# A change to a kernel

A Trainium2 kernel in raw Bass. Each change is traced through the code before it is run; then its result is given, and at the end why.

## The inputs

From the reference program:

~~~python
D_MODEL = 1024
BATCH = 1
SEQ = 512
DEPTH = 2
DEC_BATCH = 8
DEC_SEQ = 1
PAST_LEN = 1024
PAGE_SIZE = 128
HEAD_DIM = 64
D_MIX = D_MODEL
SB_HEADS = D_MIX // (4 * HEAD_DIM)
RET_HEADS = D_MIX // (4 * HEAD_DIM)
NSA_HEADS = D_MIX // (2 * HEAD_DIM)
NSA_KV = NSA_HEADS // 4
NSA_REP = NSA_HEADS // NSA_KV
D_SB = SB_HEADS * HEAD_DIM
D_RET = RET_HEADS * HEAD_DIM
D_NSA = NSA_HEADS * HEAD_DIM
D_NSA_KV = NSA_KV * HEAD_DIM
D_FF = 4 * D_MODEL
ROPE_THETA = 500000.0
ROT_DIM = HEAD_DIM // 4
RET_THETA = 10000.0
RET_CHUNK = 128
Q_BLOCK = 128
BLK_CMP = 32
BLK_SEL = 64
TOP_N = 16
WINDOW = 512
FORCE_SCORE = 1.0e4
NEG = -1.0e30
EPS = 1e-6
kernel_name = 'hymba_style_sb_retention_nsa_decoder_step'
~~~

The reference program's inputs, by name, type and shape:

~~~text
x_prompt: float32 [1, 512, 1024]
x_sample: float32 [8, 1, 1024]
cache_sb_k: float32 [2, 80, 128, 4, 64]
cache_sb_v: float32 [2, 80, 128, 4, 64]
cache_cmp_k: float32 [2, 80, 128, 2, 64]
cache_cmp_v: float32 [2, 80, 128, 2, 64]
cache_slc_k: float32 [2, 80, 128, 2, 64]
cache_slc_v: float32 [2, 80, 128, 2, 64]
state_win_k: float32 [2, 8, 512, 2, 64]
state_win_v: float32 [2, 8, 512, 2, 64]
state_ret: float32 [2, 8, 4, 64, 64]
page_table: int32 [8, 8]
norm1_g: float32 [2, 1024]
w_in: float32 [2, 1024, 3096]
nsa_q_norm: float32 [2, 64]
nsa_k_norm: float32 [2, 3, 64]
cmp_pos_k: float32 [2, 32, 64]
cmp_pos_v: float32 [2, 32, 64]
cmp_w_k: float32 [2, 64, 64]
cmp_w_v: float32 [2, 64, 64]
w_out: float32 [2, 1024, 1024]
norm2_g: float32 [2, 1024]
w_up: float32 [2, 1024, 4096]
w_down: float32 [2, 4096, 1024]
~~~

## The kernel

This version passes the check below. Parts that the changes do not touch are left out, as marked.

~~~python
import math
from contextlib import ExitStack
import numpy as np
import concourse.bass as bass
from concourse import mybir
F32 = mybir.dt.float32
BF16 = mybir.dt.bfloat16
I32 = mybir.dt.int32
ALU = mybir.AluOpType
ACT = mybir.ActivationFunctionType
AXX = mybir.AxisListType.X
P = 128
# ... lines 13 to 16 left out
HD = 64
TILES = SEQ // P + 1
# ... lines 19 to 25 left out
R_Q, R_K, R_V, R_G = 768, 1024, 1280, 1536
# ... lines 27 to 31 left out
IT_WIN, IT_KW, IT_K, IT_VW, IT_V, IT_MIX, N_ITEMS = 0, 6, 7, 15, 16, 24, 42
# ... lines 33 to 37 left out
CONST_COLS = [("ident", 128), ("neg_ones", 128), ("neg_suffix", 128), ("neg_later", 128), ("ret_mask", 128),
              ("cos_r", TILES * 32), ("sin_r", TILES * 32), ("cos_n", TILES * 8), ("sin_n", TILES * 8),
              ("decay", TILES * 8), ("gam_last", 4), ("gam_one", 2), ("blk_ind", 4), ("blk_ind32", 32), ("sub_row", 1), ("grp", 64),
# ... lines 41 to 53 left out
def shape_constants():
# ... lines 55 to 73 left out
    dec = np.zeros((P, TILES, 8))
    for t in range(4):
        j = (t * P + i)[:, None]
        dec[:, t, 0:4] = np.exp(j * lg)
        dec[:, t, 4:8] = np.exp(-j * lg) / 8.0
    dec[:, 4, 0:4] = 1.0
    dec[:, 4, 4:8] = 1.0 / 8.0
    put("decay", dec)
    put("gam_last", np.broadcast_to(np.exp((SEQ - 1) * lg), (P, 4)))
# ... lines 83 to 85 left out
    put("sub_row", (i % 16)[:, None])
    put("grp", (i[:, None] // 4 == np.arange(64)[None, :] // 4))
    put("seq_ind", i[:, None] // 8 == np.arange(8)[None, :])
    put("blk_idx", np.broadcast_to(np.arange(16), (P, 16)))
# ... lines 90 to 101 left out
def rows(t):
    return P if t < 4 else NB
def cols(t):
    return slice(t * P, t * P + rows(t))
class Decoder:
    def __init__(self, nc, ctx, ins, outs, consts):
# ... lines 108 to 112 left out
        self.big = sb("big", [P, (FF // P) * TOK])
# ... lines 114 to 129 left out
        self.gates = sb("gates", [P, TILES, 24])
        self.pos8_k = sb("pos8_k", [P, 8, HD])
        self.pos8_v = sb("pos8_v", [P, 8, HD])
# ... lines 133 to 140 left out
        self.scr = sb("scr", [P, 3200])
# ... lines 142 to 148 left out
        self.spare = self.big[:, TILES * N_IN:]
# ... lines 150 to 153 left out
        self.slot_ready = [new(f"slot{s}_ready") for s in range(SLOTS)]
        self.first_ready = [new(f"slot{s}_first_ready") for s in range(SLOTS)]
        self.gathered = [[new(f"slot{s}_{kind}_gathered") for kind in ("sb", "slc")] for s in range(SLOTS)]
# ... lines 157 to 173 left out
    def sem(self, name):
        return self.free_sems.pop(0)
    def c(self, name):
        s, w = CONST_AT[name]
        return self.cst[:, s:s + w]
# ... lines 179 to 192 left out
    def slot(self, i):
        return self.ring[:, i % SLOTS, :]
    def issue_until(self, sp, l, last):
        while self.issued < min(last, N_ITEMS):
# ... lines 197 to 203 left out
            dst, a = self.slot(i), self.ins
# ... lines 205 to 226 left out
    def load_w_in(self, sp, i, lay, ready):
        c = CHUNKS[i]
        src = self.ins["w_in"][lay, :, c * 512:(c + 1) * 512].rearrange("o (k p) n -> p (o k) n", p=P)
        sp.dma_start(self.slot(i).rearrange("p (k n) -> p k n", k=KD), src).then_inc(ready, 16)
# ... lines 231 to 234 left out
    def gather(self, pool, i):
# ... lines 236 to 239 left out
        for kind, (cache, off, w) in enumerate((("sb", 0, 256), ("slc", 2048, 128))):
            src = self.ins[f"cache_{cache}_{kv}"].rearrange("l n (s i) h d -> (l n s) (i h d)", s=16)
            pool.indirect_dma_start(out=self.slot(i)[:, off:off + 8 * w], out_offset=None, in_=src,
# ... lines 243 to 270 left out
    def setup(self):
# ... lines 272 to 276 left out
        turned_of = lambda t, j: self.ps[:, 2 * (t % 2) + j, :].rearrange("p (k n) -> p k n", k=4)[:, :, 0:rows(t)]
        with nc.Block(no_gpsimd_drain=True) as block:
# ... lines 279 to 315 left out
            def _(pe):
                pe.wait_ge(first, 16)
                for t in range(TILES):
                    n = rows(t)
# ... lines 320 to 334 left out
    def finish(self):
# ... lines 336 to 338 left out
        with nc.Block(no_gpsimd_drain=True) as block:
            @block.tensor
            def _(pe):
                for t in range(TILES):
# ... lines 343 to 345 left out
                    for k in range(KD):
                        ins = pe.transpose(self.ps[0:rows(t), 2 * (t % 2) + k // 4, (k % 4) * P:(k % 4 + 1) * P],
# ... lines 348 to 350 left out
            def _(act):
                for t in range(TILES):
                    act.wait_ge(turned, t + 1)
                    act.activation(y[0:rows(t), t, 0:512], self.ps[0:rows(t), 2 * (t % 2), :], ACT.Copy
                                   ).then_inc(low, 1)
            @block.vector
            def _(dve):
                for t in range(TILES):
                    dve.wait_ge(turned, t + 1)
                    dve.tensor_copy(y[0:rows(t), t, 512:1024], self.ps[0:rows(t), 2 * (t % 2) + 1, :]
                                    ).then_inc(high, 1)
            @block.sync
            def _(sp):
                for t in range(TILES):
# ... lines 365 to 367 left out
                    sp.dma_start(dst, y[0:rows(t), t, :]).then_inc(stored, 16)
# ... lines 369 to 371 left out
        def link(instr):
            n[0] += 1
            instr.then_inc(chain, 1)
            eng.wait_ge(chain, n[0])
# ... lines 376 to 390 left out
    def project(self):
        nc, l, pj = self.nc, self.l, self.proj
        plain_mm, plain_copied = self.sem("proj_plain_mm"), self.sem("proj_plain_copied")
        m_a, m_b, m_c, m_e, m_f, m_g = (self.sem("pm_" + n) for n in ("p1", "p2", "p6", "p7", "p4", "p3"))
        n_1, n_2, n_3 = self.sem("pm_snap1"), self.sem("pm_snap2"), self.sem("pm_snap3")
        s_ready, t_ready = self.sem("pm_sums"), self.sem("pm_x_sums")
        e11, e21, e12, e22 = (self.sem("pm_" + n) for n in ("c11", "c21", "c12", "c22"))
        back_done, out_ready = self.sem("proj_turned_back"), self.sem("proj_out")
        tail_mm, tail_read = self.sem("proj_tail_mm"), self.sem("proj_tail_copied")
# ... lines 400 to 413 stand in the diff
        n1_v, n1_rt, n1_tmp = (self.scr[:, i * TOK:(i + 1) * TOK] for i in range(3))
        stage = self.scr[:, 2880:3200]
        NP = 12
        halves = (slice(0, H), slice(H, TOK))
        h0, h1 = halves
        lo, hi, LO, HI = (lambda k: 2 * k), (lambda k: 2 * k + 1), slice(0, 8, 2), slice(1, 8, 2)
        four = lambda x: x.rearrange("p (k n) -> p k n", k=4)
        x_sum = [four(self.ttf[:, 2080:3120]), four(self.ttf[:, 3120:4160]),
                 four(self.scr[:, 0:1040]), four(self.scr[:, 1040:2080])]
# ... lines 423 to 429 left out
        for c in range(6):
            self.freed[c] = ((m_f, 2 * c + 1), (s_ready, 4 * (2 * c + 1))) if c + SLOTS <= IT_KW else ()
        def weights(p):
            return self.slot(p // 2).rearrange("p (k j h n) -> p k j h n", k=KD, j=2, h=2)[:, :, p % 2]
        ms = self.stat[:, 5:75]
        msv = ms.rearrange("p (t h) -> p t h", t=TILES)
        rs = self.scr[:, 2728:2798]
        rsv = rs.rearrange("p (t h) -> p t h", t=TILES)
# ... lines 438 to 445 stand in the diff
        tk = [self.scr[:, 2464 + 48 * i:2512 + 48 * i] for i in range(4)]
        def kview(t, n):
            return pj[0:n, t, C_K:N_G].rearrange("p (c x) -> p c x", c=3)[:, :, 0:P].rearrange(
                "p c (g d) -> p c g d", g=2)
        with nc.Block(no_gpsimd_drain=True) as block:
            @block.sync
# ... lines 452 to 459 left out
            def _(pe):
                ident = self.c("ident")
                n_turns = 0
                def turn_qk():
                    nonlocal n_turns
                    t, second = divmod(n_turns, 2)
                    n = rows(t)
# ... lines 467 to 477 left out
                def turn_ret(t):
                    n = rows(t)
                    pe.wait_ge(ret_ready, t + 1)
                    if t >= 2:
                        pe.wait_ge(t_copied, 2 * TILES + t - 1)
                    for j, c0 in enumerate((R_Q, R_Q + P, R_K, R_K + P)):
# ... lines 484 to 526 left out
                def p4_p3(p):
# ... lines 528 to 532 left out
                    ins.then_inc(m_f, 1)
                    pe.wait_ge(e22, p)
                    pe.wait_ge(s_ready, 4 * p)
# ... lines 536 to 549 left out
                for p in range(1, NP):
# ... lines 551 to 558 left out
                    if p in QK_TURNS:
                        turn_qk()
                    p2(p)
                    if p in QK_TURNS:
                        turn_qk()
                    if p == TAIL_AT + 1:
# ... lines 565 to 572 left out
                    if p in QK_TURNS:
# ... lines 574 to 577 left out
                    pe.wait_ge(s_ready, 4 * p - 1)
# ... lines 579 to 590 left out
                    if p in QK_TURNS:
# ... lines 592 to 598 left out
                    if p in QK_TURNS:
# ... lines 600 to 609 left out
                    if p == TAIL_AT:
# ... lines 611 to 629 left out
            def _(act):
                n_turns = 0
                def copy_qk():
                    nonlocal n_turns
                    t, second = divmod(n_turns, 2)
                    n = rows(t)
# ... lines 636 to 643 left out
                    n_turns += 1
                def copy_ret(t):
                    n = rows(t)
                    act.wait_ge(turned, 2 * TILES + t + 1)
                    src = self.ps[:, 2 * (t % 2), :].rearrange("p (j n) -> p j n", j=4)[:, :, 0:n]
                    act.activation(self.tt[:, T_RQ:T_RQ + 4, cols(t)], src, ACT.Copy).then_inc(t_copied, 1)
# ... lines 650 to 657 stand in the diff
                        if (c == 3 and f >= 2) or (c == 4 and f < 2):
                            r0 = 2 * (f % 2)
                            dst = pj[0:n, tiles, N_Q + r0 * P:N_Q + (r0 + 2) * P].rearrange(
                                "p t (r g d) -> p t r g d", r=2, g=2)[:, :, :, g, :]
                            src = src.rearrange("p t (r d) -> p t r d", r=2)
                        else:
                            c0 = {3: R_G, 4: C_K - 2 * P}.get(c, c * 512) + f * P
# ... lines 665 to 670 left out
                def head_squares(t):
                    n = rows(t)
                    if t >= 2:
                        act.wait_ge(sq_summed, t - 1)
                    act.activation(sq_q[t % 2][0:n], pj[0:n, t, N_Q:N_Q + 512].rearrange("p (h d) -> p h d", d=HD), ACT.Square)
                    act.activation(sq_k[t % 2][0:n].rearrange("p (c g) d -> p c g d", c=3), kview(t, n), ACT.Square
# ... lines 677 to 682 stand in the diff
                    hx = slice(x * H, (x + 1) * H)
                    act.wait_ge(n1_var, x + 1)
                    act.activation(n1_rt[:, hx], n1_v[:, hx], ACT.Ln).then_inc(n1_root, 1)
                    act.wait_ge(n1_root, 2 * x + 1)
                    act.activation(n1_rt[:, hx], n1_rt[:, hx], ACT.Exp, scale=-0.5).then_inc(n1_root, 1)
                for x in range(2):
# ... lines 689 to 691 left out
                for p in range(1, NP + 1):
# ... lines 693 to 696 left out
                    if p == NORM_AT:
# ... lines 698 to 701 left out
                    if p in QK_TURNS:
# ... lines 703 to 707 left out
                    if p >= 2:
                        act.wait_ge(m_f, p - 1)
                        act.activation(fm(2 * p - 1)[:, h0], bank(p - 1, 0), ACT.Copy, scale=q_scale(p - 1)).then_inc(e21, 1)
                    if p in QK_TURNS:
                        copy_qk()
                    if p == TAIL_AT + 1:
# ... lines 714 to 718 left out
                    if p == SQUARES_AT:
                        act.wait_ge(out_ready, 12)
                        head_squares(0)
                        head_squares(1)
# ... lines 723 to 730 left out
                    take_back(2 * p - 2)
                    if p in QK_TURNS:
                        copy_qk()
                    if p == SQUARES_AT:
                        head_squares(2)
                    if p < NP:
# ... lines 737 to 743 stand in the diff
                    if p in QK_TURNS:
                        copy_qk()
                    if p == TAIL_AT:
                        act.wait_ge(tail_mm, 1)
                        act.activation(tail_fm, self.ps[:, 7, P:2 * P], ACT.Copy)
                        act.activation(pj[0:NB, 4, N_G:N_IN], self.ps[0:NB, 7, 2 * P:2 * P + 24], ACT.Copy
                                       ).then_inc(tail_read, 1)
                    if p in (POOL_FROM + 1, POOL_FROM + 3):
                        n = (p - POOL_FROM) // 2
                        act.wait_ge(c_pooled, NB * (n + 1))
                        act.activation(c_pl[:, 256 * n:256 * (n + 1)], self.ps[:, 7, P:3 * P], ACT.Copy
# ... lines 755 to 761 stand in the diff
                    copy_ret(t)
            @block.vector
            def _(dve):
                link = self.linker(dve, "proj_dve_chain")
                cosr = self.c("cos_r").rearrange("p (t x) -> p t x", t=TILES)
# ... lines 767 to 773 stand in the diff
                dve.wait_ge(self.gain_ready, 16)
                dve.tensor_scalar(self.g1[:], self.g1[:], -0.5, None, ALU.mult).then_inc(gain_halved, 1)
                dve.wait_ge(gain_halved, 1)
                for x in range(2):
                    hx = halves[x]
                    dve.wait_ge(n1_root, 2 * x + 2)
                    link(dve.tensor_tensor(n1_tmp[:, hx], n1_rt[:, hx], n1_rt[:, hx], ALU.mult))
# ... lines 781 to 791 left out
                link(dve.tensor_scalar(self.row_f[:], self.row_f[:], 16.0, self.c("sub_row"), ALU.mult, ALU.add))
# ... lines 793 to 795 left out
                def sums_123(p):
# ... lines 797 to 801 left out
                    dve.tensor_tensor(w_sum[0], w[:, LO, 1, :], w[:, HI, 1, :], ALU.add).then_inc(s_ready, 1)
                    dve.tensor_tensor(w_sum[2], w[:, LO, 0, :], w[:, LO, 1, :], ALU.subtract).then_inc(s_ready, 1)
                    dve.wait_ge(s_ready, 4 * p - 3)
                    dve.tensor_tensor(w_sum[1], w_sum[0], w[:, LO, 0, :], ALU.subtract).then_inc(s_ready, 1)
                def sum_4(p):
                    if p >= 2:
                        dve.wait_ge(m_g, p - 1)
                    dve.wait_ge(s_ready, 4 * p - 1)
                    dve.tensor_tensor(w_sum[3], weights(p)[:, HI, 0, :], w_sum[1], ALU.subtract).then_inc(s_ready, 1)
# ... lines 811 to 824 left out
                def head_sums():
                    for t in range(TILES):
                        n = rows(t)
                        dve.wait_ge(sq_made, t + 1)
                        dve.tensor_reduce(msv[0:n, t, 0:8], sq_q[t % 2][0:n], AXX, ALU.add)
                        dve.tensor_reduce(msv[0:n, t, 8:14], sq_k[t % 2][0:n], AXX, ALU.add).then_inc(sq_summed, 1)
                    dve.wait_ge(sq_summed, TILES)
# ... lines 832 to 837 left out
                def queries(t):
                    n = rows(t)
                    q = pj[0:n, t, N_Q:N_Q + 512].rearrange("p (h d) -> p h d", d=HD)
                    link(dve.tensor_tensor(q, q, rsv[0:n, t, 0:8].unsqueeze(2).broadcast_to([n, 8, HD]), ALU.mult))
                    link(dve.tensor_tensor(q, q, self.gq[0:n].unsqueeze(1).broadcast_to([n, 8, HD]), ALU.mult))
                    self.rope(dve, link, q, 8, cosn[0:n, t, :].unsqueeze(1).broadcast_to([n, 8, 8]),
# ... lines 844 to 858 stand in the diff
                    x = pj[0:n, t, R_Q:R_V].rearrange("p (h d) -> p h d", d=HD)
# ... lines 860 to 867 stand in the diff
                dve.wait_ge(t_ready, 1)
                dve.tensor_tensor(x_sum[1], x[:, HI, h1], x_sum[0], ALU.subtract).then_inc(t_ready, 1)
                sums_123(1)
                dve.tensor_tensor(x_sum[2], x[:, HI, h1], x[:, LO, h1], ALU.subtract).then_inc(t_ready, 1)
                dve.wait_ge(t_ready, 2)
                dve.tensor_tensor(x_sum[3], x[:, HI, h0], x_sum[1], ALU.subtract).then_inc(t_ready, 1)
                for p in range(1, NP + 1):
# ... lines 875 to 890 left out
                    if p == SQUARES_AT:
                        head_sums()
                    if p == NORM_AT:
                        head_roots()
                        queries(0)
                        queries(1)
                    if p == 9:
# ... lines 898 to 923 stand in the diff
                for i in range(CMP_BUFS):
                    self.gather_cmp(pool, i)
                pool.wait_ge(self.small_ready, self.n_small)
                for i in range(C_ITEMS):
                    pool.wait_ge(self.cmp_gathered[i % CMP_BUFS], 16 * (i // CMP_BUFS + 1))
                    part = self.cmp_buffer(i).rearrange("p (i g d) -> p i g d", i=8, g=2)
                    pos8 = (self.pos8_k, self.pos8_v)[i // NB]
                    pool.tensor_tensor(part, part, pos8[:].unsqueeze(2).broadcast_to([P, 8, 2, HD]), ALU.mult
# ... lines 932 to 937 left out
                for t in range(TILES):
                    n = rows(t)
                    for j in range(3):
                        kk = kview(t, n)[:, j]
                        r = rsv[0:n, t, 8 + 2 * j:10 + 2 * j].unsqueeze(2).broadcast_to([n, 2, HD])
                        link(pool.tensor_tensor(kk, kk, r, ALU.mult))
                        link(pool.tensor_tensor(kk, kk, self.gk[0:n, j].unsqueeze(1).broadcast_to([n, 2, HD]),
                                                ALU.mult))
                        self.rope(pool, link, kk, 8, cosn[0:n, t, :].unsqueeze(1).broadcast_to([n, 2, 8]),
# ... lines 947 to 952 stand in the diff
                 (stage, self.consts[:, N_KEEP:N_CONST]),
                 (self.gq[:], a["nsa_q_norm"][lay].rearrange("o d -> (o d)").partition_broadcast(P)),
                 (self.gk[:].rearrange("p c d -> p (c d)"),
                  a["nsa_k_norm"][lay].rearrange("o c d -> (o c d)").partition_broadcast(P))]
        loads += [(self.pages[16 * j:16 * (j + 1), :],
                   a["page_table"].rearrange("b j -> j b")[j].partition_broadcast(16)) for j in range(NPAGE)]
        for pos, pos8, phi, wp, wf in ((self.pos_k, self.pos8_k, self.phi_k, "cmp_pos_k", "cmp_w_k"),
                                       (self.pos_v, self.pos8_v, self.phi_v, "cmp_pos_v", "cmp_w_v")):
# ... lines 961 to 977 left out
        o, l, pj = self.outs, self.l, self.proj
# ... lines 979 to 988 left out
    def stick_breaking_and_retention(self):
        nc, pj, o, a = self.nc, self.proj, self.outs, self.ins
        lay = bass.ds(self.l, 1)
        kv_mm, kv_read, st_ready = (self.sem(s) for s in ("ret_kv_mm", "ret_kv_summed", "ret_state"))
        s_ready, masked, pv_done, o_taken = (self.sem(s) for s in ("ret_inner", "ret_masked", "ret_pv", "ret_out_read"))
# ... lines 994 to 1004 left out
        slot = self.slot(IT_K + 1)
        lbuf = [self.xt[:, 0:PACKED], self.xt[:, PACKED:2 * PACKED]]
        ebuf = [self.xt[:, 2 * PACKED:3 * PACKED], self.scr[:, 0:PACKED]]
        ibuf = [self.scr[:, PACKED + x * 512:PACKED + (x + 1) * 512] for x in range(2)]
        kv_sum = self.scr[:, 2304:2816]
        sb_z = [self.psf[:, 0:PACKED], self.psf[:, 1536:1536 + PACKED]]
        sq = slot[:, 2048:3072].rearrange("p (h d) -> p h d", d=HD)
        state = slot[:, 3648:3776]
        mu, var, r, tmp = (self.small[:, 16 * i:16 * i + 16] for i in range(4))
        st = slot[:, 0:1024].rearrange("p (b x e) -> p b x e", b=NB, x=2)
        v_rows = slot[:, 1024:2048]
        vb = v_rows.rearrange("p (b x e) -> p b x e", b=NB, x=2)
        osb = slot[0:32, 3584:3648]
        orow = slot[0:NB, 3072:3328]
        s_sq = slot[0:NB, 3328:3584]
# ... lines 1020 to 1024 left out
        kw = self.spare[:, 0:1024].rearrange("p (i n) -> p i n", i=8)
        pl = self.spare[:, 1024:1056]
        self.k_diag = self.scr[:, 2912:2944]
        vcmp = self.scr[0:16, 3072:3200]
        repeat = self.spare[0:16, 512:640]
        self.v_diag = self.spare[:, 0:512]
        with nc.Block(no_gpsimd_drain=True) as block:
            @block.tensor
            def _(pe):
# ... lines 1034 to 1043 left out
                def key_values():
                    for t in range(4):
                        for h in range(4):
                            ins = pe.matmul(self.ps[(h % 2) * HD:(h % 2 + 1) * HD, 7,
                                                    t * P + (h // 2) * HD:t * P + (h // 2 + 1) * HD],
                                            pj[:, t, R_K + h * HD:R_K + (h + 1) * HD],
                                            pj[:, t, R_V + h * HD:R_V + (h + 1) * HD], start=True, stop=True,
                                            skip_group_check=True)
                    ins.then_inc(kv_mm, 1)
                def ret_scores(h):
# ... lines 1054 to 1059 left out
                    ins.then_inc(s_ready, 1)
                def ret_products(h):
                    p0, x = (h % 2) * HD, h // 2
                    pe.wait_ge(masked, h + 1)
                    for t in range(4):
                        out = self.ps[:, 7, t * HD:(t + 1) * HD]
                        ins = pe.matmul(out, ibuf[h % 2][:, t * P:(t + 1) * P], pj[:, t, R_V + h * HD:R_V + (h + 1) * HD],
# ... lines 1067 to 1193 left out
            def _(dve):
# ... lines 1195 to 1210 left out
                def mask_inner(h):
                    dve.wait_ge(s_ready, h + 1)
                    dve.tensor_tensor(ibuf[h % 2].rearrange("p (t n) -> p t n", t=4),
                                      self.ps[:, 7, :].rearrange("p (t n) -> p t n", t=4),
                                      self.c("ret_mask").unsqueeze(1).broadcast_to([P, 4, P]), ALU.mult).then_inc(masked, 1)
# ... lines 1216 to 1222 left out
                def sample_states():
                    dve.wait_ge(v_read, 48)
                    kt = self.tt[:, T_RK:T_RK + 2, SEQ:TOK].rearrange("p x b -> p b x").unsqueeze(3).broadcast_to(
# ... lines 1226 to 1248 left out
                dve.tensor_copy(repeat.rearrange("p (h j) -> p h j", h=8),
                                self.c("ident")[0:16, 0:16].unsqueeze(1).broadcast_to([16, 8, 16]))
# ... lines 1251 to 1253 left out
                dve.tensor_tensor(
                    self.v_diag.rearrange("p (r g d) -> p g r d", g=2, r=4),
                    self.ps[:, 6, 2 * P:3 * P].rearrange("p (g d) -> p g d", g=2).unsqueeze(2).broadcast_to([P, 2, 4, HD]),
                    self.c("own_row").rearrange("p (g r) -> p g r", g=2).unsqueeze(3).broadcast_to([P, 2, 4, HD]),
# ... lines 1258 to 1262 left out
                for half in range(2):
                    p = slice(half * HD, (half + 1) * HD)
                    ins = dve.tensor_tensor(state[p].rearrange("p (x e) -> p x e", x=2),
                                            kv_sum[p, 3 * P:4 * P].rearrange("p (x e) -> p x e", x=2),
                                            self.c("gam_last")[p, half:4:2].unsqueeze(2).broadcast_to([HD, 2, HD]), ALU.mult)
# ... lines 1268 to 1277 left out
                xc = pj[:, 0:4, R_Q:R_Q + 256].rearrange("p t (h d) -> p t h d", h=4)
                xg = pj[:, 0:4, R_Q:R_Q + 256]
                dve.wait_ge(mu_done, 4)
                link(dve.tensor_scalar(mu, mu, 1.0 / HD, None, ALU.mult))
                link(dve.tensor_tensor(xc, th(sq), mu.rearrange("p (t h) -> p t h", t=4).unsqueeze(3).broadcast_to(
# ... lines 1283 to 1286 left out
                link(dve.tensor_tensor(xg, xg, pj[:, 0:4, R_G:R_G + 256], ALU.mult))
# ... lines 1288 to 1292 left out
                link(dve.tensor_tensor(ov, ov, s_mu.unsqueeze(2).broadcast_to([NB, 4, HD]), ALU.subtract))
# ... lines 1294 to 1296 left out
                link(dve.tensor_tensor(orow, orow, pj[0:NB, 4, R_G:R_G + 256], ALU.mult))
                dve.wait_ge(root, 2)
                self.refine_rsqrt(dve, link, r, var, tmp)
                link(dve.tensor_tensor(xc, xc, r.rearrange("p (t h) -> p t h", t=4).unsqueeze(3).broadcast_to(
# ... lines 1301 to 1303 left out
                link(dve.tensor_tensor(pj[0:NB, 4, R_Q:R_Q + 256].rearrange("p (h d) -> p h d", h=4), ov,
                                       s_r.unsqueeze(2).broadcast_to([NB, 4, HD]), ALU.mult))
            @block.sync
            def _(sp):
                for s in self.even + self.first_ready + [self.gain_ready, self.small_ready]:
                    sp.sem_clear(s)
                sp.dma_start(s_v, pj[0:NB, 4, R_V:R_V + 256]).then_inc(v_stored, 16)
                sp.dma_start(s_g, self.gates[0:NB, 4, :]).then_inc(v_stored, 16)
# ... lines 1312 to 1320 left out
                with nc.allow_non_contiguous_dma("sample gates"):
# ... lines 1322 to 1343 left out
            def _(pool):
                for i in range(8):
                    kv, t = divmod(i, 4)
                    src = pj[:, t, (C_K, C_V)[kv]:(C_K, C_V)[kv] + P].rearrange("p (g d) -> p g d", g=2)
                    pos = (self.pos_k, self.pos_v)[kv][:].unsqueeze(1).broadcast_to([P, 2, HD])
# ... lines 1349 to 1395 left out
    def prompt_sparse(self):
        pj = self.proj
# ... lines 1398 to 1401 left out
        quad = lambda rows, c0: pj[:, rows, c0:c0 + 512].rearrange("p t (b x) -> p t b x", b=2)
# ... lines 1403 to 1408 left out
        own_gates = self.gates[:].rearrange("p t (h c) -> p t h c", c=3)
# ... lines 1410 to 1419 left out
        slot = lambda u, g: (2 * u + g) % 4
        n_heads = lambda w: 2 * sum(br > 0 for _, br, _ in pairs[:w])
        def scores(pe, u):
# ... lines 1423 to 1425 left out
            if br == 0:
                s = bank(u, 0)
                mask = self.cmp_neg_b[:, qt * 16:qt * 16 + 16].unsqueeze(1).broadcast_to([P, 8, 16])
# ... lines 1429 to 1444 left out
        def turn(pe, w, g):
# ... lines 1446 to 1454 left out
            for b in range(1 if br == 0 else qt + 1):
                ins = pe.transpose(turn_bank(g)[:, b * P:(b + 1) * P], prob[slot(w, g)][:, b * P:(b + 1) * P],
# ... lines 1457 to 1491 left out
        def act_steps(act):
            def exp(u, g):
# ... lines 1494 to 1501 left out
                pr = prob[slot(u, g)]
                if br == 0:
                    act.activation(pr[:, 0:P], pr[:, 0:P], ACT.Exp).then_inc(exp_done, 2)
                else:
                    act.activation(pr[:, 0:nk], bank(u, g)[:, 0:nk], ACT.Exp, bias=nmax[slot(u, g)],
                                   accum_out=rsum[:, slot(u, g):slot(u, g) + 1]).then_inc(exp_done, 1)
            def scale(w, g):
# ... lines 1509 to 1511 left out
                k = slot(w, g)
# ... lines 1513 to 1556 left out
        def dve_steps(dve):
            link = self.linker(dve, "ns_dve_chain")
            def norm(w):
                qt, br, r = pairs[w]
                dve.wait_ge(exp_done, 2 * w + 2)
                if br == 0:
                    pv = prob[slot(w, 0)][:, 0:P].rearrange("p (h n) -> p h n", h=8)
                    link(dve.tensor_reduce(rsum8, pv, AXX, ALU.add))
                    link(dve.reciprocal(wgt, rsum8))
# ... lines 1566 to 1568 left out
                    dve.tensor_tensor(pv, pv, wgt.unsqueeze(2).broadcast_to([P, 8, 16]), ALU.mult).then_inc(w_ready, 1)
                    return
                k = slot(w, 0)
                gate = own_gates[:, qt, :, br].rearrange("p (g r) -> p r g", g=2)[:, r]
                link(dve.reciprocal(rcp[:, k:k + 2], rsum[:, k:k + 2]))
                dve.tensor_tensor(rcp[:, k:k + 2], rcp[:, k:k + 2], gate, ALU.mult).then_inc(w_ready, 1)
            def largest(u):
                qt, br, r = pairs[u]
                if br == 0:
# ... lines 1578 to 1582 left out
                    dve.tensor_tensor(prob[slot(u, 0)][:, 0:P].rearrange("p (h n) -> p h n", h=8), src,
                                      max8.unsqueeze(2).broadcast_to([P, 8, 16]), ALU.subtract).then_inc(nmax_ready, 2)
                    return
                for g in range(2):
                    dve.wait_ge(qk_done, 2 * u + g + 1)
                    dve.tensor_reduce(nmax[slot(u, g)], bank(u, g)[:, 0:(qt + 1) * P], AXX, ALU.max, negate=True
# ... lines 1589 to 1597 left out
    def sample_cached(self):
        pj, ident = self.proj, self.c("ident")
        sem = self.sem
# ... lines 1601 to 1620 left out
        scr = self.scr
        kt = [scr[:, 0:512], scr[:, 512:1024]]
        R = NB * 8
        pslc, pwin = pj[0:R, 0, R_K:R_K + 1025], pj[0:R, 1, R_K:R_K + 513]
        d_slc, d_win = scr[0:R, 2944:3008], scr[0:R, 3008:3072]
        pcmp, few = self.few[0:R, 0:32], self.few[0:R, 32:34]
        imp, t16, pen = self.few[0:R, 34:50], self.few[0:R, 50:66], self.few[0:R, 66:82]
        masked = scr[0:R, 2048:2304]
        z, lsb, esb = scr[:, 2560:2816], scr[:, 2304:2560], pj[:, 1, 2048:2304]
# ... lines 1630 to 1632 left out
        self.o_sample = scr[:, 3128:3176]
# ... lines 1634 to 1640 left out
        slc_pad, sb_pad, win_pad = unused[:, 0:2048], unused[:, 2048:4096], scr[:, 0:1024]
# ... lines 1642 to 1656 left out
        for b in range(NB):
            s = self.slot(IT_KW)
            units.append((IT_KW, [s[:, (b * 4 + j) * P:(b * 4 + j + 1) * P] for j in range(4)], (6, 0), b))
        for b in range(NB):
            s = self.slot(IT_K + b)
# ... lines 1662 to 1667 left out
        def pe_steps(pe):
# ... lines 1669 to 1705 left out
            for i in range(7, -1, -1):
                row = lsb[:, i * 32:(i + 1) * 32].unsqueeze(1)
                ins = pe.matmul(cum[:, 0:(i + 1) * 32], self.c("neg_suffix"), row.broadcast_to([P, i + 1, 32]),
                                start=(i == 7), stop=True, skip_group_check=True)
                if i < 7:
                    ins = pe.matmul(cum[:, (i + 1) * 32:256], self.c("neg_later"), row.broadcast_to([P, 7 - i, 32]),
# ... lines 1712 to 1733 left out
            pe.matmul(self.ps[:, 4, :], zero_row, zero_row.unsqueeze(1).broadcast_to([1, 4, P]), start=True, stop=False,
# ... lines 1735 to 1740 left out
            w = self.slot(IT_VW)
# ... lines 1742 to 1753 left out
            for step in range(2 * NB):
                b, part = divmod(step, 2)
                self.wait_item(pe, IT_V + b)
                w = self.slot(IT_V + b)
# ... lines 1758 to 1786 left out
        def sum_products(dve, b, half):
            if half == 1:
                self.wait_item(dve, IT_K + b, (0,))
                dve.tensor_tensor(prod[1][:, 512:1024].rearrange("p (i n) -> p i n", i=2),
                                  self.slot(IT_K + b)[:, 1536:2048].rearrange("p (i n) -> p i n", i=2),
                                  self.q_everywhere[:, b * 256:(b + 1) * 256].unsqueeze(1).broadcast_to([P, 2, 256]),
# ... lines 1793 to 1798 left out
        def dve_steps(dve):
# ... lines 1800 to 1823 left out
            link(dve.tensor_tensor(masked.rearrange("p (b n) -> p b n", b=NB),
                                   self.ps[0:R, 6, 0:256].rearrange("p (b n) -> p b n", b=NB),
                                   own.unsqueeze(2).broadcast_to([R, NB, 32]), ALU.mult))
            link(dve.tensor_reduce(pcmp, masked.rearrange("p (b n) -> p n b", b=NB), AXX, ALU.add))
            link(dve.tensor_tensor(masked[:, 0:16].rearrange("p (j b) -> p j b", j=2),
                                   self.ps[0:R, 6, 256:272].rearrange("p (j b) -> p j b", j=2),
                                   own.unsqueeze(1).broadcast_to([R, 2, NB]), ALU.mult))
# ... lines 1831 to 1840 left out
            link(dve.reciprocal(sm(4), sm(5)))
# ... lines 1842 to 1845 left out
            link(dve.tensor_tensor(pcmp_own.rearrange("p (b n) -> p b n", b=NB),
                                   pcmp.unsqueeze(1).broadcast_to([R, NB, 32]),
                                   own.unsqueeze(2).broadcast_to([R, NB, 32]), ALU.mult))
# ... lines 1849 to 1861 left out
            link(dve.tensor_tensor(pv, pv, pen.unsqueeze(1).unsqueeze(3).broadcast_to([R, 8, 16, 8]), ALU.add))
# ... lines 1863 to 1869 left out
            link(dve.reciprocal(sm(10), sm(11)))
# ... lines 1871 to 1873 left out
            link(dve.reciprocal(sm(13), sm(14)))
# ... lines 1875 to 1887 left out
            for f in range(2):
                src = self.ps[:, 7, 0:256].rearrange("p (i b h) -> p b i h", i=4, b=NB)[:, 4 * f:4 * f + 4]
                dve.tensor_copy(nsa_fill(scr, 4, f), src)
# ... lines 1891 to 1897 left out
            dve.tensor_tensor(o_kept.rearrange("p (j d) -> p j d", j=8), self.ps[:, 4, :].rearrange("p (j d) -> p j d", j=8),
                              self.c("own_head").unsqueeze(2).broadcast_to([P, 8, HD]), ALU.mult).then_inc(kept, 1)
# ... lines 1900 to 1934 left out
        def pool_steps(pool):
# ... lines 1936 to 1941 left out
            for b in range(NB):
# ... lines 1943 to 1945 left out
                for half in range(2):
# ... lines 1947 to 1949 left out
                    pool.tensor_tensor(prod[half][:, 0:n * 256].rearrange("p (i n) -> p i n", i=n),
                                       self.slot(IT_K + b)[:, half * 1024:half * 1024 + n * 256].rearrange(
                                           "p (i n) -> p i n", i=n),
                                       self.q_everywhere[:, b * 256:(b + 1) * 256].unsqueeze(1).broadcast_to(
# ... lines 1954 to 1967 left out
    def mix_and_mlp(self):
        nc, l, pj = self.nc, self.l, self.proj
        sem = self.sem
        turned, t_copied, s_placed = sem("op_turned"), sem("op_copied"), sem("op_sample_placed")
        m_a, m_b, m_c, m_e, m_f, m_g = (sem("mx_" + n) for n in ("p1", "p2", "p6", "p7", "p4", "p3"))
        n_1, n_2, n_3 = sem("mx_snap1"), sem("mx_snap2"), sem("mx_snap3")
        s_ready, e11, e21, e12, e22 = (sem("mx_" + n) for n in ("sums", "c11", "c21", "c12", "c22"))
# ... lines 1975 to 1985 left out
        for item in range(IT_MIX, N_ITEMS):
            last = 2 * (item - IT_MIX) + 2
            self.freed[item] = ((m_f, last), (s_ready, 4 * last))
# ... lines 1989 to 1995 left out
        sums = [four(self.scr[:, 0:2048]), four(self.ttf[:, M:M + 2048])]
        tmps = [self.scr[:, 2048:3088], self.ttf[:, M + 2048:M + 3088]]
# ... lines 1998 to 2003 left out
        def weights(u):
            item = IT_MIX + u // 2
            w = self.slot(item).rearrange("p (k j h n) -> p k j h n", k=KD, j=2, h=2)
# ... lines 2007 to 2017 left out
        with nc.Block(no_gpsimd_drain=True) as block:
# ... lines 2019 to 2036 left out
            def _(pe):
                ident = self.c("ident")
                for t in range(4):
                    for k in range(2):
                        ins = pe.transpose(self.ps[:, t, k * P:(k + 1) * P], pj[:, t, R_Q + k * P:R_Q + (k + 1) * P], ident)
                    ins.then_inc(turned, 1)
                for x in range(2):
                    ins = pe.transpose(self.ps[:, 4, x * P:x * P + NB], pj[0:NB, 4, R_Q + x * P:R_Q + (x + 1) * P],
# ... lines 2045 to 2076 left out
                def p4_p3(u):
# ... lines 2078 to 2082 left out
                    ins.then_inc(m_f, 1)
                    pe.wait_ge(e22, u + 1)
                    pe.wait_ge(s_ready, 4 * u + 4)
# ... lines 2086 to 2089 left out
                for u in range(N + 1):
# ... lines 2091 to 2104 left out
                    if u < N:
# ... lines 2106 to 2111 left out
                        pe.wait_ge(s_ready, 4 * u + 3)
# ... lines 2113 to 2268 left out
            def _(dve):
                link = self.linker(dve, "mx_dve_chain")
                def weight_sums(u):
# ... lines 2272 to 2276 left out
                    dve.tensor_tensor(s[:, 0], w[:, LO, 1, :], w[:, HI, 1, :], ALU.add).then_inc(s_ready, 1)
                    dve.tensor_tensor(s[:, 2], w[:, LO, 0, :], w[:, LO, 1, :], ALU.subtract).then_inc(s_ready, 1)
                    dve.wait_ge(s_ready, 4 * u + 1)
                    dve.tensor_tensor(s[:, 1], s[:, 0], w[:, LO, 0, :], ALU.subtract).then_inc(s_ready, 1)
                    dve.wait_ge(s_ready, 4 * u + 3)
                    dve.tensor_tensor(s[:, 3], w[:, HI, 0, :], s[:, 1], ALU.subtract).then_inc(s_ready, 1)
                def gated(u, j, src, r):
# ... lines 2284 to 2299 left out
                for u in range(N + 1):
# ... lines 2301 to 2315 left out
                    if u >= 1:
                        w = u - 1
                        kind, q, i = units[w]
                        if kind == "up":
                            dve.wait_ge(e11, w + 1)
                            gated(w, 0, tmp(w, 0), r0)
                            dve.wait_ge(m_f, w + 1)
# ... lines 2323 to 2326 left out
                        else:
                            dve.wait_ge(m_f, w + 1)
# ... lines 2329 to 2351 left out
                    if u >= 1 and kind == "up":
                        dve.wait_ge(e12, w + 1)
                        gated(w, 1, tmp(w, 1), r1)
                        gated(w, 2, tmp(w, 2), r1)
# ... lines 2356 to 2389 left out
~~~

## The check

Each version is built for the chip and then run in the instruction-level simulator with its race detector on. The run must end, and the outputs must be finite and agree with the reference within bounds. A version can fail by a data race, a semaphore race, a deadlock, NaN or inf, wrong values, a read of memory that it has not written, or a refusal by the build. The simulator fills memory that was never written with NaN and refuses most reads of bytes that still belong to an earlier tile.

## Change 1, to the kernel above

~~~diff
--- before.py
+++ after.py
@@ -400,14 +400,15 @@
         turned, t_copied = self.sem("qk_turned"), self.sem("qk_copied")
         ret_ready, q_ready, k_ready = self.sem("ret_roped"), self.sem("nsa_q_ready"), self.sem("nsa_k_ready")
         exps, var_ready, root, rs_ready = (self.sem(s) for s in ("gate_exp", "head_var", "head_root", "head_rstd"))
-        sq_made, sq_summed, gated = self.sem("head_squares"), self.sem("head_sums"), self.sem("gates_applied")
+        sq_made, sq_summed = self.sem("head_squares"), self.sem("head_sums")
+        gate_made, roped = self.sem("ret_gate_made"), self.sem("ret_turned")
         n1_var, n1_root, n1_r, xn_ready = self.sem("n1_var"), self.sem("n1_root"), self.sem("n1_r"), self.sem("n1_x")
         gain_halved = self.sem("n1_gain")
         rows_ready, c_weighted, c_summed, c_pooled, c_pool_copied, c_mapped, c_map_copied = (
             self.sem(s) for s in ("gather_rows", "cmp_weighted", "cmp_summed", "cmp_pooled", "cmp_pool_copied",
                                   "cmp_mapped", "cmp_map_copied"))
         C_ITEMS, SUM_FROM, POOL_FROM, MAP_AT = 2 * NB, 3, 4, 8
-        TAIL_AT, SQUARES_AT, NORM_AT, QK_TURNS = 2, 7, 8, (10, 11)
+        TAIL_AT, SQUARES_AT, NORM_AT, GATES_AT, QK_TURNS = 2, 7, 8, 10, (10, 11)
         c_sum = [self.spare[:, P * x:P * (x + 1)] for x in range(8)]
         c_pl = pj[:, 4, 1024:1536]
         H = TOK // 2
@@ -438,8 +439,7 @@
         tmp70 = self.scr[:, 2656:2726]
         sq_q = [pj[:, 2 * x, 1024:1536].rearrange("p (h d) -> p h d", d=HD) for x in range(2)]
         sq_k = [pj[:, 2 * x + 1, 1024:1408].rearrange("p (h d) -> p h d", d=HD) for x in range(2)]
-        pos8_v = self.pos8_v[:].rearrange("p i d -> p (i d)")
-        e_rg = [pj[:, 4, 0:256], pj[:, 4, 256:512], pos8_v[:, 0:256], pos8_v[:, 256:512], self.scr[:, 2880:3136]]
+        e_rg = [self.slot(4)[:, 256 * t:256 * (t + 1)] for t in range(TILES)]
         tq = [self.scr[:, 2080 + 64 * i:2144 + 64 * i] for i in range(4)]
         t_ret = [self.spare[:, 256 * i:256 * (i + 1)] for i in range(4)]
         tail_fm = self.scr[:, 2336:2336 + P]
@@ -650,8 +650,6 @@
                 def take_back(u):
                     c, f = place(u)
                     act.wait_ge(back_done, u + 1)
-                    if u == 20:
-                        act.wait_ge(gated, 2)
                     for n, tiles, src in ((P, slice(0, 4), self.ps[:, 3, :]), (NB, slice(4, 5), sample_bank(u)))[only_sample(u):]:
                         src = src.rearrange("p (t n) -> p t n", n=P)
                         g = {3: 0, 4: 1}.get(c)
@@ -677,6 +675,9 @@
                                    ).then_inc(sq_made, 1)
                 def gate_exps(t):
                     n = rows(t)
+                    if t == 0:
+                        act.wait_ge(m_f, 9)
+                        act.wait_ge(s_ready, 36)
                     act.activation(self.gates[0:n, t, :], pj[0:n, t, N_G:N_IN], ACT.Exp, scale=-1.0)
                     act.activation(e_rg[t][0:n], pj[0:n, t, R_G:R_G + 256], ACT.Exp, scale=-1.0).then_inc(exps, 1)
                 for x in range(2):
@@ -737,7 +738,7 @@
                         snap(p, m_e, 2 * p + 1, h1, n_3)
                     if p == SQUARES_AT:
                         head_squares(3)
-                    if p == NORM_AT:
+                    if p == GATES_AT:
                         gate_exps(0)
                         gate_exps(1)
                     take_back(2 * p - 1)
@@ -755,7 +756,7 @@
                                        ).then_inc(c_pool_copied, 1)
                     if p == SQUARES_AT:
                         head_squares(4)
-                    if p == NORM_AT:
+                    if p == GATES_AT:
                         for t in range(2, TILES):
                             gate_exps(t)
                 for t in range(2, TILES):
@@ -767,7 +768,6 @@
                 sinr = self.c("sin_r").rearrange("p (t x) -> p t x", t=TILES)
                 cosn = self.c("cos_n").rearrange("p (t x) -> p t x", t=TILES)
                 sinn = self.c("sin_n").rearrange("p (t x) -> p t x", t=TILES)
-                dec = self.c("decay").rearrange("p (t x) -> p t x", t=TILES)
                 for x in range(2):
                     dve.tensor_scalar(n1_v[:, x * H:(x + 1) * H], self.ps[:, 3 + 4 * x, 0:H], -1.0 / D, EPS, ALU.mult,
                                       ALU.add).then_inc(n1_var, 1)
@@ -844,15 +844,13 @@
                               sinn[0:n, t, :].unsqueeze(1).broadcast_to([n, 8, 8]),
                               [z[0:n].rearrange("p (h d) -> p h d", h=8) for z in tq], [n, 8])
                     dve.tensor_copy(tq[0][0:n, 0:1], tq[1][0:n, 0:1]).then_inc(q_ready, 1)
-                def apply_gates(t):
+                def make_gates(t):
                     n = rows(t)
                     dve.wait_ge(exps, t + 1)
-                    dve.tensor_scalar(e_rg[t][0:n], e_rg[t][0:n], 1.0, None, ALU.add)
-                    link(dve.tensor_scalar(self.gates[0:n, t, :], self.gates[0:n, t, :], 1.0, None, ALU.add))
+                    dve.tensor_scalar(self.gates[0:n, t, :], self.gates[0:n, t, :], 1.0, None, ALU.add)
+                    link(dve.tensor_scalar(e_rg[t][0:n], e_rg[t][0:n], 1.0, None, ALU.add))
                     dve.reciprocal(self.gates[0:n, t, :], self.gates[0:n, t, :])
-                    link(dve.reciprocal(e_rg[t][0:n], e_rg[t][0:n]))
-                    dve.tensor_tensor(pj[0:n, t, R_G:R_G + 256], pj[0:n, t, R_G:R_G + 256], e_rg[t][0:n],
-                                      ALU.mult).then_inc(gated, 1)
+                    dve.reciprocal(e_rg[t][0:n], e_rg[t][0:n]).then_inc(gate_made, 1)
                 def ret_rope(t):
                     n = rows(t)
                     dve.wait_ge(out_ready, 18)
@@ -860,8 +858,7 @@
                     self.rope(dve, link, x, 32, cosr[0:n, t, :].unsqueeze(1).broadcast_to([n, 8, 32]),
                               sinr[0:n, t, :].unsqueeze(1).broadcast_to([n, 8, 32]),
                               [q[0:n].rearrange("p (h d) -> p h d", h=8) for q in t_ret], [n, 8])
-                    dve.tensor_tensor(x, x, dec[0:n, t, :].unsqueeze(2).broadcast_to([n, 8, HD]), ALU.mult
-                                      ).then_inc(ret_ready, 1)
+                    dve.tensor_copy(t_ret[0][0:n, 0:1], t_ret[1][0:n, 0:1]).then_inc(roped, 1)
                 dve.wait_ge(xn_ready, 2 * KD)
                 x = self.xtv
                 dve.tensor_tensor(x_sum[0], x[:, LO, h1], x[:, LO, h0], ALU.subtract).then_inc(t_ready, 1)
@@ -898,26 +895,25 @@
                         for t in range(2, TILES):
                             queries(t)
                     if p == 10:
-                        for t in range(2):
-                            apply_gates(t)
+                        for t in range(3):
+                            ret_rope(t)
                     if p == 11:
-                        for t in range(1, 3):
+                        for t in range(3, TILES):
                             ret_rope(t)
+                        make_gates(0)
+                        make_gates(1)
                     if p < NP:
                         dve.wait_ge(m_e, p)
                         dve.wait_ge(n_3, p)
                         combine(p, 2 * p + 1, h1, 2, e22)
                     if p + 1 < NP:
                         sums_123(p + 1)
-                    if p == 10:
-                        ret_rope(0)
-                for t in range(3, TILES):
-                    ret_rope(t)
                 for t in range(2, TILES):
-                    apply_gates(t)
+                    make_gates(t)
             @block.gpsimd
             def _(pool):
                 link = self.linker(pool, "proj_pool_chain")
+                dec = self.c("decay").rearrange("p (t x) -> p t x", t=TILES)
                 cosn = self.c("cos_n").rearrange("p (t x) -> p t x", t=TILES)
                 sinn = self.c("sin_n").rearrange("p (t x) -> p t x", t=TILES)
                 pool.wait_ge(rows_ready, 1)
@@ -947,6 +943,17 @@
                                   sinn[0:n, t, :].unsqueeze(1).broadcast_to([n, 2, 8]),
                                   [z[0:n, 0:16].rearrange("p (g d) -> p g d", g=2) for z in tk], [n, 2])
                     pool.tensor_copy(tk[0][0:n, 0:1], tk[1][0:n, 0:1]).then_inc(k_ready, 1)
+                for t in range(TILES):
+                    n = rows(t)
+                    pool.wait_ge(roped, t + 1)
+                    x = pj[0:n, t, R_Q:R_V].rearrange("p (h d) -> p h d", d=HD)
+                    pool.tensor_tensor(x, x, dec[0:n, t, :].unsqueeze(2).broadcast_to([n, 8, HD]), ALU.mult
+                                       ).then_inc(ret_ready, 1)
+                for t in range(TILES):
+                    n = rows(t)
+                    pool.wait_ge(gate_made, t + 1)
+                    x = pj[0:n, t, R_G:R_G + 256]
+                    pool.tensor_tensor(x, x, e_rg[t][0:n], ALU.mult)
     def small_loads(self, sp, stage):
         a, o, lay = self.ins, self.outs, bass.ds(self.l, 1)
         loads = [(self.w_tail[:, :, 0:24], a["w_in"][lay, :, N_G:N_IN].rearrange("o (k p) n -> p (o k) n", p=P)),
~~~

### Trace

1. The diff, in order.
- Semaphores: `gated` goes; `gate_made` and `roped` come. `GATES_AT = 10` is new.
- `e_rg` moves from `pj[:, 4, 0:512]`, `pos8_v` and `scr[:, 2880:3136]` to `self.slot(4)[:, 0:1280]`, five 256-column pieces.
- `take_back` loses `act.wait_ge(gated, 2)` at u = 20.
- `gate_exps(0)` gains waits on `m_f` 9 and `s_ready` 36; all five calls move from p = 8 to p = 10.
- `apply_gates` becomes `make_gates`, which no longer touches `pj`.
- `ret_rope` ends with a copy incrementing `roped`, in place of the decay multiply. Calls 0..2 move to p = 10 and 3..4 to p = 11; `make_gates(0)` and `(1)` run at p = 11, the rest after the loop.
- GpSimd gains five decay multiplies (incrementing `ret_ready`) and five gate multiplies on `pj[.., R_G:R_G + 256]`.

2. Is slot 4 free when the exponentials write it? `weights(p)` uses `slot(p // 2)`, so slot 4 serves units 8 and 9. Freeing a chunk takes `(m_f, 2 * c + 1), (s_ready, 4 * (2 * c + 1))`: for c = 4, 9 and 36, exactly the two added waits. VectorE sums read slot 4 last in `sum_4(9)`, whose increment is the 36th; the first sums are `sums_123(1)`, four per unit, so the count agrees. The matmuls reading raw weights end with the ninth `m_f`. Calls t = 1..4 follow on the same queue.

3. Can those waits hang? ScalarE at p = 10 already passes `act.wait_ge(m_f, p - 1)`, which is 9. The 36th `s_ready` belongs to unit 9 and needs `m_g` 8 and `s_ready` 35; nothing there waits for `exps`. The first VectorE wait on `exps` is now at p = 11. No cycle.

4. Does the next load of slot 4 come too early? Its next item is 4 + SLOTS. `freed[c]` is nonempty only when `c + SLOTS <= IT_KW`, so for c = 4 only with SLOTS at most 2. Chunk 5 and the other `w_in` chunks coexist with the ring, and an empty tuple points to a refill after this block. SLOTS and `issue_until` are left out, so the exact place of that refill is not visible.

5. What did the removed wait protect? Units u = 20 to 23 write chunk 0, columns 0..511, where `e_rg[0:2]` used to lie in tile 4. That tenant has gone. `pos8_v` and `scr[:, 2880:3136]` also lose their tenant, which removes hazards rather than adding any. `R_G` comes from chunk 3, f < 2; it was already usable at p = 8, so p = 10 is later and safe.

6. `ret_rope(0)` now stands before the p = 10 `combine`. Could its `dve.wait_ge(out_ready, 18)` wait on that combine? Output u = 17 is taken by `take_back(2 * p - 1)` at p = 9 on ScalarE. The combine at p = 10 itself waits `n_3` 10, produced by the ScalarE snap at p = 10, later in that queue than `take_back(17)`. So a run that reached combine 10 before had already met 18. Moving the wait ahead creates no cycle.

7. `t_ret` shares `spare[:, 0:1024]` with `c_sum`. The TensorE pooling of all 16 items is counted by `act.wait_ge(c_pooled, NB * (n + 1))` at p = 7, value 16. ScalarE then reaches `take_back(17)`, and VectorE waits for `out_ready` 18 before it ropes. Ordered.

8. Is the rope finished when `roped` increments? The old code read `x` directly after `self.rope` for the decay multiply, so the chain already covers its last writes. The copy follows on VectorE, a strict FIFO. Between consecutive calls the copy writes one column of `t_ret[0]` and the next rope may write it again with no link between. That is write after write on one engine; nothing on another engine reads that column. The Trainium skill's VectorE page says the DRAIN does not make a same-engine read after write safe, but names no write-after-write fault. How the rope starts is left out; a small doubt remains.

9. GpSimd decay multiplies: `wait_ge(roped, t + 1)`, then `x` for [n, 8, 64] in SBUF, fp32, with broadcast `dec` defined on the pool now. Legal operands. TensorE reads after `pe.wait_ge(ret_ready, t + 1)`; five increments, final value 5. The queue reaches them after the `k_ready` loop, which needs head statistics from p = 8, not any retention turn. TensorE reaches `turn_ret(0)`, its first wait for `ret_ready`, only after the ten q/k turns, so pool work has no backward edge.

10. `make_gates`: the first add is on `gates`, then `link` on the `e_rg` add; the chain wait covers both since the later one completes after. Then two reciprocals, the second incrementing `gate_made`, written to slot 4. The pool waits `gate_made` t + 1 and reads `e_rg[t]`. Cross-engine read covered.

11. The final pool multiply of `R_G` carries no increment, and the block is `nc.Block(no_gpsimd_drain=True)`. Who reads it next? VectorE in the next block: `xg * pj[:, 0:4, R_G:...]` and `orow * pj[0:NB, 4, R_G:...]`. Is there an order beyond the block end? In that block the pool does position multiplies on `C_K` and `C_V`, apparently the source of the compressed rows VectorE reads at `self.ps[:, 6, 2 * P:3 * P]` into `v_diag`, which precedes the gate products. The waits of that chain are left out. If it runs through a pool increment, a completed later pool instruction on the same partitions' cores stands after the gate multiply. A missing order here would be a data race; the printed lines do not establish one.

12. Consecutive pool gate multiplies touch different tiles and keep the partition split, so no core reads another core's writes. `R_G` reads by ScalarE end at `exps`, which precede `gate_made` through VectorE.

13. Weighing: the slot 4 reuse is closed by the waits 9 and 36, and the moved rope by `n_3`. The riskiest access is the unincremented pool write to `R_G` at the block's end, followed by the later refill of slot 4. No printed line turns either into a certain fault, so the forecast is a pass, with a data race as the main alternative.

Verdict before the run: it passes the check (chance of passing: 62 in 100).

### Result

The version failed with a data race.

~~~text
RaceCondition: Single-core race (core 0)
WRITE(big) without proper synchronization with prior op WRITE(big) which is DVE instruction #206, but this WRITE is only synchronized with DVE instructions through #205.
Prior Instruction I-1837 : DVE TensorCopy wait:S[even46]>=34 out=[dt.float32@big_set+15480:[[16640, 128], [1, 1]]] in=[dt.float32@big_set+15736:[[16640, 128], [1, 1]]]  update:S[even33]++1
Current Instruction I-1839 : DVE TensorTensor wait:S[even18]>=18 out=[dt.float32@big_set+15480:[[16640, 128], [1, 256]]] in=[dt.float32@big_set+3864:[[16640, 128], [64, 8], [1, 32]], dt.float32@cst_set+672:[[1252, 128], [0, 8], [1, 32]]] op=AluOpType.mult 
~~~

## Trying a fix

Step 8 paired these two writes: I-1837 is `ret_rope(0)`'s copy (even33, `roped`), I-1839 opens `ret_rope(1)` (input 3864 = 3096 + `R_Q`), both at 15480, `t_ret[0]`. The next rope must await `roped`. Step 11's uncounted pool write needs a completion wait too.

~~~diff
--- before.py
+++ after.py
@@ -855,4 +855,6 @@
                     n = rows(t)
                     dve.wait_ge(out_ready, 18)
+                    if t:
+                        dve.wait_ge(roped, t)
                     x = pj[0:n, t, R_Q:R_V].rearrange("p (h d) -> p h d", d=HD)
                     self.rope(dve, link, x, 32, cosr[0:n, t, :].unsqueeze(1).broadcast_to([n, 8, 32]),
@@ -954,5 +956,6 @@
                     pool.wait_ge(gate_made, t + 1)
                     x = pj[0:n, t, R_G:R_G + 256]
-                    pool.tensor_tensor(x, x, e_rg[t][0:n], ALU.mult)
+                    pool.tensor_tensor(x, x, e_rg[t][0:n], ALU.mult).then_inc(ret_ready, 1)
+                pool.wait_ge(ret_ready, 2 * TILES)
     def small_loads(self, sp, stage):
         a, o, lay = self.ins, self.outs, bass.ds(self.l, 1)
~~~

Call t now waits for t increments of `roped`, all from earlier copies in the same queue, so it cannot hang. The pool's gate products raise `ret_ready` from 5 to 10; TensorE waits for at most 5, and later increments follow the counted ones. The final pool wait completes the products before the block ends undrained. What remains open is the left-out refill of slot 4 and other accesses the first race hid; a pass is likelier than not. Chance of passing: 73 in 100.

The patched version passed the check.

The run confirms the `roped` wait as a cure for the reported race; the patched version was not run on a chip. A wait after the copy, inside `ret_rope`, would serve too. The GpSimd completion wait was not tested alone: that step 11's write "needs" it is a guess at left-out waits, and it may be more order than needed.

## Why change 1 failed

The deciding rule is the message's: two VectorE writes of the same bytes need a wait or an explicit drain between them that covers the completion of the first, and queue order does not replace it.

In the older kernel the last operation of `ret_rope` was the decay multiply. It wrote `x`, outside `t_ret`, so no write of `t_ret` followed the rope's own chained steps. Neither run shows harm on a chip. The stale same-engine accesses on VectorE that the Trainium skill reports as measured are reads after a write, while this pair is two writes.

The trace in hindsight. Step 8 went wrong. It saw that the copy "writes one column of `t_ret[0]` and the next rope may write it again with no link between", then set this aside because "nothing on another engine reads that column". It assumed that strict FIFO order satisfies the detector. Step 13 then ranked the unincremented `R_G` write as the riskiest access and left the `t_ret[0]` overlap out of the weighing.

The printed neighbours showed the danger. `queries` ends with the same kind of copy into `tq[0]`, but the next call opens with two `link(dve.tensor_tensor(q, q, ...))`, whose chain waits cover the earlier copy before the rope reuses `tq`. GpSimd's copy into `tk[0]` is followed by linked `kk` multiplies likewise. `ret_rope` shows no linked instruction before `self.rope`, and `for t in range(3): ret_rope(t)` runs calls back to back.

Step 11's doubt about the `R_G` multiply was left open. The failing run stopped at the earlier race, and the patched version adds a wait there, so neither run shows whether that write was a fault.

To carry over. When the last instruction of a VectorE helper writes scratch that the next call reuses, check whether that call rewrites the scratch before any wait that covers the instruction. For two VectorE writes of the same bytes, queue order alone does not satisfy the race detector.
